# A change to a kernel

A Trainium2 kernel in raw Bass. Each change is traced through the code before it is run; then its result is given, and at the end why.

## The inputs

From the reference program:

~~~python
D_MODEL = 2048
BATCH = 1
SEQ = 256
DEPTH = 1
GRID_W = 64
D_ATTN = D_MODEL // 2
HEAD_DIM = 128
N_ATTN_HEADS = D_ATTN // HEAD_DIM
WIN_R = 8
WIN_C = 16
D_REC = D_MODEL - D_ATTN
REC_BLOCKS = 8
REC_BLOCK_W = D_REC // REC_BLOCKS
CONV_W = 4
C_RG = 8.0
D_IN_PROJ = 3 * D_ATTN + 2 * D_REC
D_FF = -(-8 * D_MODEL // (3 * 256)) * 256
D_PLE = 256
EPS = 1e-6
NEG_INF = -1e9
GLA_HEADS = 4
GLA_DK = 64
GLA_DV = 128
GLA_GATE_RANK = 16
GLA_TAU = 16.0
GLA_CHUNK = 64
DIL_HEADS = 12
DIL_PATTERNS = ((128, 1), (512, 4), (2048, 16))
ROPE_THETA = 500000.0
ROPE_DIM = HEAD_DIM // 4
MASK_VALUE = -1e30
PEER_HEADS = 8
PEER_NKEYS = 128
PEER_NEXPERTS = PEER_NKEYS * PEER_NKEYS
PEER_QDIM = 256
PEER_TOPK = 16
PEER_TOKEN_BLOCK = 128
GLA_QK_W = GLA_HEADS * GLA_DK
GLA_V_W = GLA_HEADS * GLA_DV
DIL_W = DIL_HEADS * HEAD_DIM
MIX_W = GLA_V_W + DIL_W
IN_SPLITS = (GLA_QK_W, GLA_QK_W, GLA_V_W, GLA_GATE_RANK, GLA_GATE_RANK, GLA_V_W, DIL_W, DIL_W, DIL_W)
IN_W = sum(IN_SPLITS)
def setup_inputs(seed=0):
    out = dict(first_inputs(seed))
    for name, value in second_inputs(seed + 1).items():
        if name != "x":
            out[name + "_2"] = value
    return out
def setup_inputs(seed=0):
    import zlib
    import numpy as np
    out = dict(_drawn_inputs(seed))
    spreads = {}
    factors = {'rpb': 4.123,
     'b_rg_a': 8.0,
     'b_rg_i': 8.0,
     'g_attn_out': 3.862,
     'g_rec_out': 3.746,
     'g_mix_post': 2.938,
     'g_ffn_pre': 3.043,
     'g_ffn_post': 3.99,
     'g_ple_pre': 7.586,
     'g_ple_post': 4.067,
     'norm1_g_2': 5.567,
     'gla_up_f_2': 3.262,
     'gla_bias_f_2': 6.991,
     'gla_up_b_2': 3.577,
     'gla_bias_b_2': 7.076,
     'gla_out_g_2': 25.692,
     'q_norm_g_2': 8.0,
     'k_norm_g_2': 8.0,
     'norm2_g_2': 33.68}
    for name, (base, spread) in spreads.items():
        noise = np.random.default_rng([zlib.crc32(name.encode()), seed]).standard_normal(out[name].shape)
        drawn = base * np.exp(spread * noise) if base else spread * noise
        out[name] = jnp.asarray(drawn.astype(out[name].dtype))
    for name, factor in factors.items():
        out[name] = (out[name] * factor).astype(out[name].dtype)
    return out
~~~

## The kernel

This version passes the check below. Parts that the changes do not touch are left out, as marked.

~~~python
import numpy as np
import concourse.bass as bass
from concourse import mybir
from contextlib import ExitStack
F32 = mybir.dt.float32
F32R = mybir.dt.float32r
U32 = mybir.dt.uint32
BF16 = mybir.dt.bfloat16
ALU = mybir.AluOpType
ACT = mybir.ActivationFunctionType
AX = mybir.AxisListType
P = 128
# ... lines 13 to 30 left out
STAGES = [("in1", 80), ("out1", 32), ("ffn", 176), ("down", 88), ("gate", 36), ("in2", 96),
          ("out2", 32), ("query", 32), ("peer_down", 256), ("peer_up", 256)]
ROUND0, _n = {}, 0
for _name, _pieces in STAGES:
    ROUND0[_name] = _n // 4
# ... lines 36 to 38 left out
def after(name, pieces):
    return 4 * ROUND0[name] + pieces
# ... lines 41 to 53 left out
def shape_constants():
# ... lines 55 to 69 left out
    key, query = lane[:, None], lane[None, :]
    put("causal", np.stack([same & (key <= query), same & (key > query)], 1))
# ... lines 72 to 81 left out
def build(nc, stream, cols, cons, band, dil, x, rpb, w_gates, gains, p_t, w_gd, up_fb,
          qk_gain, qk_cols, sub_keys, spill, side_acts, out):
    ctx = ExitStack()
    with ctx:
# ... lines 86 to 99 left out
        i_t, j_t = (place(n, [P, T], 1024 * k) for k, n in enumerate(("i_t", "j_t")))
# ... lines 101 to 110 left out
        xh, xl = xx[:, :, 0, :], xx[:, :, 1, :]
# ... lines 112 to 124 left out
        ident_2 = cons_sb[:, 0:P // 2].bitcast(BF16)
        def st(i, n=1):
            return small[:, i:i + n]
        ps = ctx.enter_context(nc.psum_tensor("ps", [P, 8, 512], F32))
# ... lines 129 to 133 left out
        dch, ach = sem("dve_chain"), sem("act_chain")
# ... lines 135 to 168 left out
        gate_summed, up_summed, down_summed = (sem(n) for n in (
            "gate_summed", "up_summed", "down_summed"))
# ... lines 171 to 323 left out
        UP0 = ROUND0["peer_up"]
# ... lines 325 to 340 left out
        GATE0 = 48
# ... lines 342 to 345 left out
        def gated_before(j):
            return 0 if j < GATE0 else HOTS * min(2 * (j - GATE0) + 1, GROUPS)
        hx_end = place("hx_end", [P, TT, PIECE], X_AT + 8192)
        class Chain:
            def __init__(self, eng, s):
                self.eng, self.s, self.n, self.reg, self.per, self.k = eng, s, 0, None, 0, 0
            def value(self):
                return self.n if self.reg is None else self.reg * self.per + (self.n + self.k)
            def inc(self, ins):
                if self.reg is None:
# ... lines 356 to 388 left out
        def _(sp):
# ... lines 390 to 405 left out
            with sp.Fori(1, UP0) as i:
# ... lines 407 to 410 left out
            def up_load(u):
                if u < 4:
                    sp.wait_ge(lo_done[u], UP0 * 2)
                elif u == 4:
                    sp.wait_ge(gated_done, GROUPS)
                    sp.wait_ge(unit_used, after("peer_down", 2 * (GATE0 + GROUPS // 2) + 8))
# ... lines 417 to 444 left out
        def _(pool):
# ... lines 446 to 459 left out
            with pool.Fori(1, UP0) as i:
# ... lines 461 to 497 left out
        def _(act):
# ... lines 499 to 515 left out
            def x_split(n, gain, *kbs):
                for kb in kbs:
                    act.wait_ge(tr_done, 16 * n + kb + 1)
                    nc.scalar.activation(xh[:, kb, :], tr_slot(kb % 8), ACT.Copy,
# ... lines 520 to 543 left out
            def norm(n, gain, following):
                r0 = ROUND0[following]
# ... lines 546 to 620 left out
            def attend(n0, heads, slots, times):
                s_sb, p_sb_, pt = slots
                def exps(h):
                    n = n0 + h
                    act.wait_ge(at_m, n + 1)
                    for qt in range(TT):
                        if times is None:
# ... lines 628 to 649 left out
            def mo_split(branch, blocks, r0=None):
                src, to, kb0 = ((xc, xrec[:, :, 0, :], 8), (attn_t, xh, 0))[branch]
                for n in blocks:
# ... lines 653 to 655 left out
                    if r0 is not None and n in (3, 5):
# ... lines 657 to 686 left out
            r0 = ROUND0["out1"]
# ... lines 688 to 724 left out
            r0 = ROUND0["out1"]
# ... lines 726 to 731 left out
            take_ahead(ROUND0["ffn"], 0, 1)
# ... lines 733 to 742 left out
            r0 = ROUND0["ffn"]
# ... lines 744 to 760 left out
            with act.Fori(2, FB // 2 - 1) as i:
# ... lines 762 to 766 left out
            r0 = ROUND0["down"]
            for c in range(4):
                with act.Fori(0, 5) as i:
# ... lines 770 to 781 left out
            take_ahead(ROUND0["gate"], 0, 1)
# ... lines 783 to 785 left out
            r0 = ROUND0["gate"]
# ... lines 787 to 826 left out
            take_ahead(ROUND0["in2"], 0, 1)
# ... lines 828 to 897 left out
            for u in range(ATT0 + 4):
                take_hi(ROUND0["in2"] + u // 4, u % 4)
                for f, *a in tasks.get(u, []):
                    f(*a)
            def att_hi(s):
                u = ATT0 + s
                if s < ATT_PIECES:
                    take_hi(ROUND0["in2"] + u // 4, u % 4)
# ... lines 906 to 922 left out
            with act.Fori(4, 8) as i:
                for k in range(4):
                    take_hi(i + ROUND0["out2"], k)
            for c in range(3):
                x_squares(4, c)
            take_ahead(ROUND0["query"], 0, 1)
            x_squares(4, 3)
            x_root(4)
            norm(4, "g_n2", "query")
            for i in range(2, 8):
                for k in range(4):
                    take_hi(ROUND0["query"] + i, k)
# ... lines 935 to 946 left out
            def expert_gelu(j):
# ... lines 948 to 951 left out
                if j < GATE0:
# ... lines 953 to 962 left out
            r0 = ROUND0["peer_down"]
# ... lines 964 to 977 left out
            for i in range(7, GATE0 // 4):
                gelu_rounds(i * 4, i * 2 + r0, 2)
            expert_gelu(GATE0 - 2)
            def hot_rows(m):
                if m:
                    act.wait_ge(gmat_done, m)
                for n in range(HOTS):
                    t = HOTS * m + n
                    chain.inc(nc.scalar.activation(hot_i[:, n, :], iota_act[:], ACT.Abs,
                                                   scale=-1.0, bias=i_t[:, t:t + 1]))
# ... lines 988 to 990 left out
            for k in range(2):
                take_hi(r0 + GATE0 // 2, k)
# ... lines 993 to 997 left out
            for j in range(GATE0, NKEY):
                for half in range(2):
                    m, u = 2 * (j - GATE0) + half, 2 * j + 2 + half
# ... lines 1001 to 1021 left out
            act.wait_ge(act_gated, 128 - GATE0)
# ... lines 1023 to 1041 left out
        def _(dve):
# ... lines 1043 to 1045 left out
            def x_rest(n, gain, *kbs):
                for kb in kbs:
                    dve.wait_ge(x_hi, 16 * BUILD[n] + kb + 1)
                    V.scalar_tensor_tensor(out=xl[:, kb, :], in0=tr_slot(kb % 8),
                                           scalar=col(gain, kb), in1=xh[:, kb, :].bitcast(F32),
                                           op0=ALU.mult, op1=ALU.subtract).then_inc(x_lo, 1)
            def x_scale(n, rows):
# ... lines 1053 to 1060 left out
                if rows is None:
# ... lines 1062 to 1077 left out
            def first_block(name, b):
                if b < 3:
                    dve.wait_ge(first_done, 3 * ("in1", "ffn", "in2", "query").index(name) + b + 1)
# ... lines 1081 to 1125 left out
            def z_step(z, between=()):
# ... lines 1127 to 1144 left out
                for b in between[0:1]:
# ... lines 1146 to 1150 left out
                for b in between[1:2]:
# ... lines 1152 to 1206 left out
            def attend(n0, heads, slots, bias_of, times):
                s_sb, p_sb_, pt = slots
                def first(h):
# ... lines 1210 to 1213 left out
                    if times is None:
# ... lines 1215 to 1229 left out
                def second(h):
# ... lines 1231 to 1233 left out
                    if times is not None:
# ... lines 1235 to 1441 left out
            with dve.Fori(1, FB // 2) as i:
# ... lines 1443 to 1714 left out
            for b in range(KB):
                if b < 4:
                    first_block("query", b)
                else:
                    dve.wait_ge(unit_used, after("query", 2 * b + 2))
# ... lines 1720 to 1816 left out
            V.tensor_copy(i_t[:], ps[:, 4, 0:T])
# ... lines 1818 to 1823 left out
            early_sums(*range(40, GATE0))
# ... lines 1825 to 1841 left out
            def block_sums(j):
                dve.wait_ge(unit_used, after("peer_down", 2 * j + 2))
                if j >= GATE0 + 2:
                    dve.wait_ge(free_a, 66 + j)
                    dve.wait_ge(act_gated, j - 1 - GATE0)
                V.tensor_reduce(expert_sum(j), both_sums(j % 4), AX.X, ALU.add)\
                    .then_inc(down_summed, 1)
            def gate_tokens(m):
                dve.wait_ge(gmat_done, m + 1)
                j = GATE0 + (m + 1) // 2
# ... lines 1852 to 1888 left out
            for b in range(GROUPS // 2):
                block_sums(GATE0 + b)
# ... lines 1891 to 1893 left out
                gate_block(GATE0 + b)
# ... lines 1895 to 1897 left out
            for j in range(GATE0 + GROUPS // 2, NKEY):
# ... lines 1899 to 1925 left out
                    return
                dve.wait_ge(row_used, n)
                V.scalar_tensor_tensor(out=accum(n), in0=rows_in[n % 5][:], scalar=c, in1=accum(n),
                                       op0=ALU.mult, op1=ALU.add).then_inc(row_used, 1)
            def coefs(g):
                dve.wait_ge(got_act[g], 16 * 8)
                f = slice(8 * g, 8 * g + 8)
                link(V.tensor_tensor(coef[:, f], act_q[:, f], gate_q[:, f], ALU.mult))
            def add_rows_sum(half):
                dve.wait_ge(row_used, QT * (half + 1))
                v = hx_end[QT:P, 1, :]
                link(V.tensor_tensor(v, accum(QT * half)[QT:P], v, ALU.add))
                V.tensor_tensor(v, accum(QT * half)[0:QT], v, ALU.add).then_inc(acc_read, 1)
                dve.wait_ge(acc_read, half + 1)
            def add_residual(b, parts=1):
                tt, c = out_part(b)
                v = hx_end[:, tt, c % 2 * NCH:(c % 2 + 1) * NCH]
                if tt:
                    link(V.tensor_tensor(v[0:QT], ps[0:QT, b, :], v[0:QT], ALU.add))
                    V.tensor_tensor(v[0:QT], ps[QT:P, b, :], v[0:QT], ALU.add).then_inc(fin_done, 1)
                    return
                for k in range(parts):
                    f = slice(k * NCH // parts, (k + 1) * NCH // parts)
                    V.tensor_tensor(v[:, f], ps[:, b, f], v[:, f], ALU.add).then_inc(fin_done, 1)
            for k in range(1, 4):
                up_lo(0, k)
            for r in range(1, UPS):
                rows = list(rows_at(r))
                for n in rows:
                    if n < QT and n % 8 == 0:
                        coefs(n // 8)
                if r == 31:
                    dve.wait_ge(got_h, 16)
                    add_rows_sum(0)
                up_lo(r, 1)
                for n in rows[0:1]:
                    add_row(n)
                up_lo(r, 2)
                for n in rows[1:2]:
                    add_row(n)
                up_lo(r, 3)
                for n in rows[2:]:
                    add_row(n)
                if r + 1 < UPS:
                    hidden_lo(r + 1)
                if r == 32:
                    dve.wait_ge(unit_used, after("peer_up", 128))
                    for b in range(4):
                        add_residual(b)
                    chain.wait()
            dve.wait_ge(got_h2, 16)
            add_rows_sum(1)
            for n, b in enumerate((6, 4, 7, 5)):
                dve.wait_ge(bank_done, n + 1)
                add_residual(b, 2 if b == 5 else 1)
        @block.tensor
        def _(pe):
            M = nc.tensor
            def exact(out_ap, a, b, n, start, stop):
                M.matmul(out_ap, a[0], b[0], start=start, stop=False)
                M.matmul(out_ap, a[0], b[1], start=False, stop=False)
                return M.matmul(out_ap, a[1], b[0], start=False, stop=stop)
            def ready(i, k, half):
                pe.wait_ge(lo_done[k], i * 2 + (half + 1))
            def rounded(i, k):
                pe.wait_ge(hi_done, i * 4 + (k + 1))
            def wide(i_, b_, w_h, first):
                M.matmul(ps[:, b_, :], w_h, xx[:, i_].rearrange("p a t -> p (a t)"), start=first,
# ... lines 1994 to 2002 stand in the diff
                        between()
                    rounded(i, k)
                    for four in range(2):
                        for j in range(4 * four, 4 * four + 4):
                            kb = 8 * half + j
                            wide(kb, bank, hi[:, k, j * P:(j + 1) * P], kb == 0)
                            if j % 4 == 0:
                                ready(i, k, four)
                            ins = rest(kb, bank, lo[:, k % 2, j * P:(j + 1) * P], kb == KB - 1)
                        ins.then_inc((half_used, unit_used)[four], 1)
            def turn_for(n, q, meanwhile=None):
                if q:
                    turn(n, range(2 * q + 2, min(2 * q + 4, KB)))
                else:
                    turn(n, range(2))
                if q == 0 and meanwhile:
                    meanwhile()
                pe.wait_ge(x_lo, 16 * BUILD[n] + 2 * q + 2)
            def first_blocks(i, n, rows, freed=0):
                for q in range(7):
                    turn_for(n, q, lambda: keep_busy(2 if n else 5, t_bank(0), cons_sb if n else idle))
                    if q == 0 and freed:
                        pe.wait_ge(free_d, freed)
                    if n or q:
                        rounded(i + q // 4, q % 4)
                    else:
                        pe.wait_ge(first_hi, 1)
                    for j in range(2):
                        if n == 0 and (q, j) == (0, 1):
                            rounded(0, 0)
                        if (q, j) == (0, 1):
                            turn(n, range(2, 4))
                        for b in range(4):
                            f = slice(j * NCH + b * P, j * NCH + (b + 1) * P)
                            wide(2 * q + j, b, hi[:, q % 4, f], (q, j) == (0, 0))
                            if b == 0:
                                ready(i + q // 4, q % 4, j)
                            ins = rest(2 * q + j, b, lo[:, q % 2, f], False)
                        ins.then_inc((half_used, unit_used)[j], 1)
                turn_for(n, 7)
                for j in range(2):
                    ready(i + 1, 3, j)
                for b in range(4):
                    if rows is not None and b == 2:
                        pe.wait_ge(got_const, 16)
                        pe.wait_ge(dg_done, rows + 1)
                        for tt in range(TT):
                            ins = plain(ps[:, 4, tt * P:(tt + 1) * P], ones, dg[:, tt, :], True, True)
                        ins.then_inc(rr_done, 1)
                    fs = [slice(j * NCH + b * P, j * NCH + (b + 1) * P) for j in range(2)]
                    for j in range(2):
                        wide(14 + j, b, hi[:, 3, fs[j]], False)
                        ins = rest(14 + j, b, lo[:, 1, fs[j]], j == 1)
                        if b < 3 and j == 1:
                            ins.then_inc(first_done, 1)
                        elif b == 3:
                            ins.then_inc((half_used, unit_used)[j], 1)
            def n_piece(i, k, pair, kb0, first, last, a=None, in_turn=None, between=None):
                ah, al = a or (xh, xl)
                rounded(i, k)
                for j in range(2):
                    if j and between:
                        between()
                    f = slice(j * NCH, (j + 1) * NCH)
                    def of_rounded(tt):
                        t = slice(tt * P, (tt + 1) * P)
                        M.matmul(ps[:, 2 * pair + tt, :], ah[:, kb0 + j, t], hi[:, k, f],
                                 start=first and j == 0, stop=False)
                        M.matmul(ps[:, 2 * pair + tt, :], al[:, kb0 + j, t], hi[:, k, f],
                                 start=False, stop=False)
                    def of_rest(tt):
                        t = slice(tt * P, (tt + 1) * P)
                        return M.matmul(ps[:, 2 * pair + tt, :], ah[:, kb0 + j, t],
# ... lines 2076 to 2079 left out
                        of_rest(0).then_inc(in_turn, 1)
                        of_rounded(1)
                    else:
                        of_rounded(0)
                        of_rounded(1)
                        ready(i, k, j)
                        of_rest(0)
                    of_rest(1).then_inc((half_used, unit_used)[j], 1)
            def n_chunk(i, pair, norm=None, between=None, at=4):
                for q in range(8):
                    if norm is not None:
                        turn_for(norm, q)
                    if between and q == at:
                        between()
                    n_piece(i + q // 4, q % 4, pair, 2 * q, q == 0, q == 7)
            def turn(n, kbs):
                if n and kbs and kbs[0] < 4:
                    half = kbs[0] // 2
                    for tt in range(TT):
                        if n == 4:
                            pe.wait_ge(*((xn_done, 1) if half else (xn_half, 1)))
                        else:
                            pe.wait_ge(*((h_new, 4 * (n - 1) + 1) if half and tt else
                                         (h_tt, 3 * (n - 1) + 2 * half + tt + 1)))
                        for kb in kbs:
                            ins = M.transpose(tr_slot(kb)[:, tt * P:(tt + 1) * P],
                                              (hx if n < 4 else xn)[:, tt, kb * P:(kb + 1) * P],
                                              ident)
                            if tt:
                                ins.then_inc(tr_done, 1)
                    return
                for kb in kbs:
                    if n == 0 and kb == 0:
                        pe.wait_ge(got_first_x, 16)
                    elif n == 0 and kb == 2:
                        pe.wait_ge(got_x[0], 16)
                    elif kb % 4 == 0:
                        pe.wait_ge(*((got_x[kb // 4], 16) if n == 0 else
                                     (h_new, 4 * (n - 1) + kb // 4 + 1) if n < 4 else
                                     (xn_done, kb // 4 + 1)))
                    src = hx if n < 4 else xn
                    if kb >= 4:
                        pe.wait_ge(x_lo, 16 * BUILD[n] + kb - 3)
                    for tt in range(TT):
                        ins = M.transpose(tr_slot(kb % 8)[:, tt * P:(tt + 1) * P],
                                          src[:, tt, kb * P:(kb + 1) * P], ident)
                    ins.then_inc(tr_done, 1)
            def plain(out_ap, a, b, start, stop, **kw):
                return M.matmul(out_ap, a, b, start=start, stop=stop, **kw)
            def keep_busy(n, to, what=cons_sb):
                for _ in range(n):
                    plain(to, what[:, 0:P], what[:, 0:T], True, True)
            pe.wait_ge(idle_set, 1)
            keep_busy(4, t_bank(0), idle)
            pe.wait_ge(got_ident, 16)
            def gates(g):
                z, which = g // 2, g % 2
                if g == 0:
                    pe.wait_ge(got_wg, 32)
                    pe.wait_ge(conv_done, 8)
                else:
                    pe.wait_ge(tanh_done, 8 * g)
                for n in range(8):
                    ins = plain(ps[:, 4 + n // 2, (n % 2) * T:(n % 2) * T + T],
                                wg[:, 16 * which + 8 * z + n, :], xc[:, n, :], True, True)
                ins.then_inc(gates_done, 1)
            first_blocks(0, 0, 0)
            for b in range(4, 16):
                if b >= 12:
# ... lines 2149 to 2155 stand in the diff
                pe.wait_ge(yg_summed, 6 + 2 * c)
                n_chunk(8 + 2 * c, c)
            def sums(branch):
                pe.wait_ge(mo_sq, branch + 1)
                squares = [sq_sum[:]] if branch else [th_i[:, 1, n, :] for n in range(8)]
                for n, sq in enumerate(squares):
                    ins = plain(ps[:, SUM_BANK[branch], 0:T], ones, sq, n == 0,
                                n == len(squares) - 1)
                ins.then_inc(mo_sum, 1)
            def attend(n0, heads, slots, q_of, k_of, v_of, exp_sem):
                _, p_sb_, pt = slots
                def scores(h):
                    if h >= 2:
                        pe.wait_ge(at_b, n0 + h - 1)
                    for qt in range(TT):
                        ins = plain(ps[:, 4 + h % 2, qt * T:(qt + 1) * T],
                                    q_of(h)[:, qt * P:(qt + 1) * P], k_of(h), True, True)
                    ins.then_inc(at_s, 1)
                def turned(h):
                    pe.wait_ge(at_p, n0 + h + 1)
                    if h:
                        pe.wait_ge(at_c, n0 + h)
                    for kt in range(TT):
                        for qt in range(TT):
                            ins = M.transpose(
                                ps[:, 6, kt * T + qt * P:kt * T + (qt + 1) * P],
                                p_sb_[:, h % 2, qt, kt * P:(kt + 1) * P], ident)
                    ins.then_inc(at_t, 1)
                def heads_out(h):
                    pe.wait_ge(at_c, n0 + h + 1)
                    if h:
                        exp_sem(h)
                    for kt in range(TT):
                        ins = plain(ps[:, 7, 0:T], v_of(h, kt), pt[:, h % 2, kt, :], kt == 0,
                                    kt == TT - 1)
                    ins.then_inc(at_o, 1)
                return scores, turned, heads_out
            pe.wait_ge(tanh_done, 32)
            scores, turned, heads_out = attend(
                0, HEADS1, at1, lambda h: q_t[:, h, :], lambda h: k_t[:, h, :],
# ... lines 2196 to 2202 stand in the diff
                if m == 4:
                    pe.wait_ge(free_d, 14)
                    scores(1)
                    sums(0)
                if m == 5:
                    turned(0)
                if m == 6:
                    heads_out(0)
                    turned(1)
                    pe.wait_ge(free_d, 16)
                    scores(2)
                if m == 7:
                    heads_out(1)
                    turned(2)
                if m >= 8 and m % 2 == 0:
                    pe.wait_ge(free_d, 10 + m)
                    scores(m // 2 - 1)
                    heads_out(m // 2 - 2)
                elif m >= 9:
                    turned((m - 3) // 2)
            def out1_piece(s, q, c):
                if q >= 4:
                    pe.wait_ge(x_lo, 16 + 2 * q - 6)
                    a, kb0 = (xrec[:, :, 0, :], xrec[:, :, 1, :]), 2 * q - 8
                else:
                    a, kb0 = None, 2 * q
                n_piece(ROUND0["out1"] + s // 4, s % 4, c % 2, kb0, s in (0, 1, 16, 24),
                        s + 1 in OUT1_ENDS, a, last_tt if s == 31 else None)
            pe.wait_ge(free_d, 24)
            out1_piece(0, *OUT1[0])
            pe.wait_ge(free_d, 26)
            scores(HEADS1 - 1)
            heads_out(HEADS1 - 2)
            for s in range(1, 3):
                out1_piece(s, *OUT1[s])
            turned(HEADS1 - 1)
            out1_piece(3, *OUT1[3])
            heads_out(HEADS1 - 1)
            out1_piece(4, *OUT1[4])
            out1_piece(5, *OUT1[5])
            pe.wait_ge(at_b, HEADS1)
            sums(1)
            for s in range(6, 16):
                if s == 8:
                    keep_busy(2, t_bank(6))
                if s >= 8:
                    pe.wait_ge(x_lo, 24 + 2 * OUT1[s][0] + 2)
                out1_piece(s, *OUT1[s])
            pe.wait_ge(mo_ms, 2)
            for c in range(2, 4):
                pe.wait_ge(free_d, 26 + c - 1)
                pe.wait_ge(free_a, 8 + c - 1)
                for q in range(8):
                    out1_piece(8 * c + q, q, c)
            r0 = ROUND0["ffn"]
# ... lines 2258 to 2264 stand in the diff
            pe.wait_ge(free_d, 29)
            keep_busy(5, t_bank(0))
            first_blocks(r0, 1, 1, 30)
            with pe.Fori(1, FB // 2) as i:
                ffn_blocks(i)
            r0 = ROUND0["down"]
            def down_chunk(i, c, early=False):
                for q in range(22):
                    if early and q in (0, 21):
                        pe.wait_ge(free_d, 72 if q == 0 else 74)
                    u = 22 * c + q
                    n_piece(i * 11 + (r0 + u // 4), u % 4, c, 2 * q, q == 0, q == 21,
                            (hid_h, hid_l), last_tt if (i, c, q) == (1, 1, 21) else None)
            pe.wait_ge(up_summed, FB - 1)
            down_chunk(0, 0, True)
            pe.wait_ge(up_summed, FB)
            down_chunk(0, 1)
            for c in range(2):
                pe.wait_ge(free_d, 75 + c)
                pe.wait_ge(free_a, 57 + c)
                down_chunk(1, c)
            r0 = ROUND0["gate"]
            def embedding(c, u):
                if c == 0:
                    pe.wait_ge(free_d, 77)
                    pe.wait_ge(free_a, 59)
                    pe.wait_ge(p_lo, 1)
                elif c == 1:
                    pe.wait_ge(x_lo, 16 * BUILD[2] + KB)
                else:
                    pe.wait_ge(ple_free, 2 * c - 2)
                n_piece(r0 + u // 4, u % 4, EMB[c % 2], 0, True, True, (p_h, p_l),
                        emb_tt if c == 3 else None)
            for c in range(4):
                if c < 3:
                    embedding(c, 9 * c)
                if c >= 2:
                    pe.wait_ge(sig_done, 2 * c - 2)
                for q in range(8):
                    u = 9 * c + q + (c < 3)
                    if c == 0:
                        def meanwhile():
                            pe.wait_ge(free_d, 78)
                            keep_busy(2, t_bank(2))
                        turn_for(2, q, meanwhile)
                    n_piece(r0 + u // 4, u % 4, PLE[c % 2], 2 * q, q == 0, q == 7,
                            in_turn=last_tt if (c, q) == (3, 7) else None,
                            between=(lambda: turn(2, range(2, 4))) if (c, q) == (0, 0) else None)
            embedding(3, 35)
            r0 = ROUND0["in2"]
            pe.wait_ge(ple_free, 6)
            keep_busy(7, t_bank(0))
            pe.wait_ge(sig_done, 8)
            first_blocks(r0, 3, 2)
            pe.wait_ge(g_dve, 1)
            pe.wait_ge(rbc_done, 3)
            for kb in range(KB):
                ins = exact(ps[0:32, 4, 0:T], [m[:, kb, :] for m in (wgd_h, wgd_l)],
                            [m[:, kb, :] for m in (xh, xl)], T, kb == 0, kb == KB - 1)
            ins.then_inc(g_pe, 1)
            def decay_inputs():
                pe.wait_ge(g_dve, 2)
                for m in range(4):
                    ins = plain(tr_slot(4 + m), up[:, m * P:(m + 1) * P], gd_t[:], True, True)
                ins.then_inc(g_pe, 1)
            def scores_in_chunks():
                pe.wait_ge(g_dve, 4)
                for d in range(2):
                    for tt in range(TT):
# ... lines 2334 to 2340 left out
            def turn_key_states():
                pe.wait_ge(g_dve, 5)
                for tt in range(TT):
                    for m in range(4):
                        ins = M.transpose(ps[:, 4 + tt, m * P:(m + 1) * P],
# ... lines 2346 to 2356 left out
            def gla_out():
                pe.wait_ge(g_dve, 8)
                for tt in range(TT):
                    for h in range(4):
                        bank, at_ = 4 + 2 * tt + h % 2, (h // 2) * P
                        rows = slice(64 * (h % 2), 64 * (h % 2) + 64)
                        for d in range(2):
                            o = (2 * d + h // 2) * P
                            plain(ps[:, bank, at_:at_ + P], sc_t[:, 2 * tt + h % 2, o:o + P],
                                  va[:, tt, h * P:(h + 1) * P], d == 0, False,
                                  skip_group_check=True)
                        for c in (2 * tt, 2 * tt + 1):
                            for d in range(2):
# ... lines 2370 to 2373 left out
                                ins = plain(ps[half, bank, at_:at_ + P],
# ... lines 2375 to 2378 left out
            def turn_heads(which, group, before, value):
                pe.wait_ge(qk_ready, (0, 3)[which == "k"] + group + 1)
                for j in range(4):
                    h = 4 * group + j
                    if before is not None:
                        pe.wait_ge(before, value + j + 1)
                    for tt in range(TT):
                        ins = M.transpose(qk_slot(which, h)[:, tt * P:(tt + 1) * P],
                                          qk_n[which == "k"][:, tt, h * P:(h + 1) * P], ident)
                    ins.then_inc(k_turned if which == "k" else q_turned, 1)
            def turn_gla():
                pe.wait_ge(g_dve, 11)
                for kb in range(4):
                    pe.wait_ge(q_copied, 4 + kb + 1)
                    for tt in range(TT):
                        ins = M.transpose(tr_slot(kb)[:, tt * P:(tt + 1) * P],
# ... lines 2395 to 2400 left out
            for n in range(9):
                for s_, v_ in zip((free_d, free_a), waits[n]):
                    if v_:
                        pe.wait_ge(s_, v_)
                if n == 8:
                    break
                n_chunk(r0 + 2 + 2 * n, n % 2, between=None if n else decay_inputs, at=1)
                if n in then:
                    then[n]()
            pe.wait_ge(g_dve, 9)
            turns = {0: lambda: turn_heads("k", 0, None, 0),
                     1: lambda: turn_heads("q", 0, k_copied, 0),
                     2: lambda: turn_heads("k", 1, q_copied, 0),
                     3: lambda: turn_heads("q", 1, k_copied, 4),
                     4: turn_gla,
                     5: lambda: turn_heads("q", 2, x_lo, 80),
                     6: lambda: turn_heads("k", 2, q_copied, 8)}
            for q in range(8):
                if q in turns:
                    turns[q]()
                n_piece(r0 + 18 + q // 4, q % 4, 0, 2 * q, q == 0, q == 7)
            def out2_inputs(q):
                if q < 2:
                    return (xg[:, :, 0, :], xg[:, :, 1, :]), 2 * q
                return (xq[:, :, 0, :], xq[:, :, 1, :]), 2 * q - 4
            def out2_piece(i, k, c, q):
                a, kb0 = out2_inputs(q)
                n_piece(i, k, (c + 1) % 2, kb0, q == 0, q == 7, a,
                        last_tt if (c, q) == (3, 7) else None)
            def att_piece(s):
                u = ATT0 + s
                i, k = ROUND0["in2"] + u // 4, u % 4
                if s < 16:
                    if s == 0:
                        pe.wait_ge(free_d, 89)
                        pe.wait_ge(free_a, 67)
                    if s == 8:
                        pe.wait_ge(free_d, 90)
                    q = s % 8
                    n_piece(i, k, (s // 8 + 1) % 2, 2 * q, q == 0, q == 7)
                else:
                    q, c = att_out(s)
                    if q == 0:
                        pe.wait_ge(free_d, 91 + c)
                    pe.wait_ge(x_lo, 80 + 2 * q + 2)
                    out2_piece(i, k, c, q)
            pe.wait_ge(k_copied, HEADS2)
            scores, turned, heads_out = attend(
                HEADS1, HEADS2, at2, lambda h: q_t2[:, h, :], lambda h: k_t2[:, h, :],
                lambda h, kt: vn[:, kt, h * P:(h + 1) * P], lambda h: pe.wait_ge(x_lo, 84 + h))
            scores(0)
            scores(1)
            for s in range(4):
                att_piece(s)
            for h in range(HEADS2):
                turned(h)
                att_piece(4 + 2 * h)
                if h + 2 < HEADS2:
                    scores(h + 2)
                heads_out(h)
                att_piece(5 + 2 * h)
            for s in range(4 + 2 * HEADS2, ATT_PIECES):
                att_piece(s)
            r0 = ROUND0["out2"]
            for c in range(2, 4):
                pe.wait_ge(h_new, 12 + c - 1)
                for q in range(8):
                    out2_piece(r0 + 2 * c + q // 4, q % 4, c, q)
            keep_busy(6, t_bank(4))
            pe.wait_ge(h_new, 16)
# ... lines 2471 to 2477 stand in the diff
                        pe.wait_ge(free_d, 108)
                    ins = plain(ps[:, 4 + r // 4, (r % 4) * P:(r % 4 + 1) * P],
                                qry_t[:, r, tt * P:(tt + 1) * P], keys_t[:, r, :], True, True)
                ins.then_inc(key_scores, 1)
            pe.wait_ge(free_d, 107)
# ... lines 2483 to 2511 stand in the diff
                pe.wait_ge(hot_i_done, m + 1)
                if not isinstance(m, int) or m >= 2:
                    pe.wait_ge(gated_done, m - 1)
                for n in range(HOTS):
                    ins = plain(ps[:, 4 + half, 2 * n * P:2 * (n + 1) * P], hot_i[:, n, :],
                                hot_j[:, n].rearrange("p a j -> p (a j)"), True, True)
# ... lines 2518 to 2531 stand in the diff
                rounded(r + UP0, k)
                l_a, h_a, hl_b = (hg[:, slot, k, n * P:(n + 1) * P] for n in range(3))
                for n in range(2):
                    if first and half == 0:
                        pe.wait_ge(down_summed, 127 + n)
                    elif first and n == 0:
                        pe.wait_ge(acc_read, 1)
                    f = slice(n * NCH, (n + 1) * NCH)
                    w_h, w_l = hi[:, k, f], lo_up(k)[:, f]
                    a, b = (ps[:, 4 * half + 2 * tt + n, :] for tt in range(TT))
                    if last:
                        ready(r + UP0, k, n)
                        M.matmul(b, hl_b, w_h, start=False, stop=False)
                        ins = M.matmul(b, hl_b, w_l, start=False, stop=True)
                        if half:
                            ins.then_inc(bank_done, 1)
                        exact(a, (h_a, l_a), (w_h, w_l), NCH, False, True)\
                            .then_inc(bank_done if half else (half_used, unit_used)[n], 1)
                        continue
                    M.matmul(a, h_a, w_h, start=first, stop=False)
                    M.matmul(a, l_a, w_h, start=False, stop=False)
                    M.matmul(b, hl_b, w_h, start=first, stop=False)
                    ready(r + UP0, k, n)
                    M.matmul(b, hl_b, w_l, start=False, stop=False)
                    M.matmul(a, h_a, w_l, start=False, stop=False)\
                        .then_inc((half_used, unit_used)[n], 1)
            def up_pair(i, half, first=False, last=False):
                for q in range(2):
                    for k in range(4):
                        up_piece(i * 2 + q, q, k, half, first and (q, k) == (0, 0),
                                 last and (q, k) == (1, 3))
            up_pair(0, 0, first=True)
            with pe.Fori(1, 15) as i:
                up_pair(i, 0)
            up_pair(15, 0, last=True)
            up_pair(16, 1, first=True)
            with pe.Fori(17, 31) as i:
                up_pair(i, 1)
            up_pair(31, 1, last=True)
def pieces_t(w, blocks):
    w = w.reshape(2, 8, P, -1, P)[:, :, :, blocks]
    return w.transpose(3, 0, 2, 1, 4).reshape(-1, P, PIECE)
def pieces_first(w, blocks):
    w = w.reshape(8, 2, P, -1, P)[:, :, :, blocks]
    return w.transpose(0, 2, 1, 3, 4).reshape(-1, P, PIECE)
def pieces_n(w, first, chunks):
    w = w[:, first:first + chunks * NCH].reshape(-1, 2, P, chunks, NCH)
    return w.transpose(3, 0, 2, 1, 4).reshape(-1, P, PIECE)
def pieces_two(w):
    w = w[:, 0:2 * NCH].reshape(-1, 2, P, 2, NCH)
    return w.transpose(0, 3, 2, 1, 4).reshape(-1, P, PIECE)
def pieces_in_turn(w, order):
    w = w.reshape(-1, 2, P, 4, NCH).transpose(0, 3, 2, 1, 4)
    return np.stack([w[q, c] for q, c in order]).reshape(-1, P, PIECE)
def lay_out(x, p, g_mix_pre, w_in, rpb, conv_w, conv_b, w_rg_a, b_rg_a, w_rg_i, b_rg_i, lam,
            g_attn_out, g_rec_out, w_out, g_mix_post, g_ffn_pre, w_ffn_gate, w_ffn_up, w_ffn_down,
            g_ffn_post, g_ple_pre, w_ple_gate, w_ple_proj, g_ple_post, norm1_g_2, w_in_2,
            gla_up_f_2, gla_bias_f_2, gla_up_b_2, gla_bias_b_2, gla_out_g_2, q_norm_g_2,
            k_norm_g_2, w_out_2, norm2_g_2, peer_w_query_2, peer_sub_keys_2, peer_down_2,
            peer_up_2):
    c, band, dil = shape_constants()
    win, win2 = w_in[0], w_in_2[0]
    gate_up = np.stack([pieces_t(w_ffn_gate[0], np.arange(FB)).reshape(FB, 2, P, PIECE),
                        pieces_t(w_ffn_up[0], np.arange(FB)).reshape(FB, 2, P, PIECE)], 1)
    rest = np.concatenate([win2[:, 512:1024], win2[:, 1056:]], 1)
    down = peer_down_2[0].reshape(P, NKEY, 2, 8, P).transpose(1, 2, 4, 3, 0)
    up = peer_up_2[0].reshape(P, NKEY, 2, PIECE).transpose(2, 1, 0, 3)
    stream = np.concatenate([
# ... lines 2600 to 2667 left out
~~~

## The check

Each version is built for the chip and then run in the instruction-level simulator with its race detector on. The run must end, and the outputs must be finite and agree with the reference within bounds. A version can fail by a data race, a semaphore race, a deadlock, NaN or inf, wrong values, a read of memory that it has not written, or a refusal by the build. The simulator fills memory that was never written with NaN and refuses most reads of bytes that still belong to an earlier tile. The race detector takes semaphore waits and drains, with what follows from them, as order. Queue order serves between TensorE's matmuls and transposes, except in the row-tile case below; on another engine it does not order a compute instruction's write after an earlier compute instruction's read, whatever the distance. It also counts as data races, when nothing orders them, two engines on one PSUM bank and 32-partition quadrant, reads included; two matmuls from different row tiles of one tiling mode into one bank and quadrant; and two Pool instructions in which different Q7 cores both read or both write the same 16 partitions, the cores being counted from each operand's start partition. A wait on an engine's compute instruction covers its earlier compute instructions. Most reads of SBUF or PSUM bytes last written under another tensor's name are refused, padding included.

## Change 1, to the kernel above

~~~diff
--- before.py
+++ after.py
@@ -1994,9 +1994,9 @@
                          stop=False)
             def rest(i_, b_, w_l, last):
                 return M.matmul(t_bank(b_), w_l, xh[:, i_, :], start=False, stop=last)
-            def t_block(i, k0, bank, short=False, between=None):
-                if short:
-                    M.matmul(ps[:, bank, 0:P], ident_2, ident_2, start=True, stop=True)
+            def t_block(i, k0, bank, short=None, between=None):
+                if short is not None:
+                    M.matmul(ps[:, bank, 0:P], short, short, start=True, stop=True)
                 for half in range(2):
                     k = k0 + half
                     if half and between:
@@ -2149,7 +2149,7 @@
                     pe.wait_ge(yg_summed, b - 11)
                 else:
                     pe.wait_ge(free_d, b - 3)
-                t_block(b // 2, 2 * (b % 2), b % 4, b % 4 == 0)
+                t_block(b // 2, 2 * (b % 2), b % 4, ident_2 if b % 4 == 0 else None)
                 if b in (8, 10, 12, 14):
                     gates((b - 8) // 2)
             for c in range(2):
@@ -2196,7 +2196,7 @@
                 lambda h, kt: v_n[:, kt, h * P:(h + 1) * P], lambda h: pe.wait_ge(at_f, h))
             for m in range(16):
                 pe.wait_ge(free_d, 9 + m // 2 if m < 4 else 10 + m - 3)
-                t_block(12 + m // 2, 2 * (m % 2), m % 4, m % 4 == 0)
+                t_block(12 + m // 2, 2 * (m % 2), m % 4, ident_2 if m % 4 == 0 else None)
                 if m == 3:
                     pe.wait_ge(free_d, 12)
                     scores(0)
@@ -2258,7 +2258,7 @@
             def ffn_blocks(i):
                 for s in range(2):
                     pe.wait_ge(gate_raw, i * 2 + (s - 1))
-                    t_block(i * 2 + (r0 + s), 0, 2 * s, s == 0)
+                    t_block(i * 2 + (r0 + s), 0, 2 * s, ident_2 if s == 0 else None)
                     pe.wait_ge(up_summed, i * 2 + (s - 1))
                     t_block(i * 2 + (r0 + s), 2, 2 * s + 1)
             pe.wait_ge(free_a, 11)
@@ -2471,7 +2471,7 @@
             first_blocks(ROUND0["query"], 4, None)
             for b in range(4, KB):
                 pe.wait_ge(free_d, 92 + b - 3)
-                t_block(ROUND0["query"] + b // 2, 2 * (b % 2), b % 4, b % 4 == 0)
+                t_block(ROUND0["query"] + b // 2, 2 * (b % 2), b % 4, ident_2 if b % 4 == 0 else None)
             def scores_of_keys(tt):
                 for r in range(16):
                     if (tt, r) == (0, 15):
@@ -2483,29 +2483,31 @@
             pe.wait_ge(got_keys, 32)
             scores_of_keys(0)
             r0 = ROUND0["peer_down"]
-            def down_blocks(i, gates_at=None, short=True):
+            x_2 = xh[:, 0, 0:P // 2].bitcast(BF16)
+            def down_blocks(i, gates_at=None, shorts=()):
                 for j in range(4):
                     pe.wait_ge(down_summed, i * 4 + (j - 3))
-                    t_block(i * 2 + (r0 + j // 2), 2 * (j % 2), j, short and j == 0,
+                    t_block(i * 2 + (r0 + j // 2), 2 * (j % 2), j, x_2 if j in shorts else None,
                             (lambda j=j: gates_at(i, j, 0)) if gates_at else None)
                     if gates_at:
                         gates_at(i, j, 1)
             for j in range(4):
-                t_block(r0 + j // 2, 2 * (j % 2), j, j == 0)
+                t_block(r0 + j // 2, 2 * (j % 2), j, ident_2 if j == 0 else None)
             with pe.Fori(1, 3) as i:
-                down_blocks(i, None, False)
+                down_blocks(i)
             pe.wait_ge(lists_read, 16)
             scores_of_keys(1)
-            with pe.Fori(3, 10) as i:
-                down_blocks(i)
+            down_blocks(3, None, (0, 3))
+            with pe.Fori(4, 10) as i:
+                down_blocks(i, None, (0,))
             pe.wait_ge(route_ready, 1)
             for k in range(3):
                 for tt in range(TT):
                     ins = M.transpose(ps[:, 4 + k, tt * P:(tt + 1) * P],
                                       route[:, k, tt * P:(tt + 1) * P], ident)
             ins.then_inc(route_turned, 1)
-            with pe.Fori(10, GATE0 // 4) as i:
-                down_blocks(i, None, False)
+            down_blocks(10, None, (1,))
+            down_blocks(11)
             def gates_of(i, j, half):
                 m = i * 8 + (2 * (j - GATE0) + half)
                 pe.wait_ge(hot_done, m + 1)
@@ -2518,14 +2520,13 @@
                 ins.then_inc(gmat_done, 1)
             pe.wait_ge(routed, 1)
             g0 = GATE0 // 4
-            down_blocks(g0, gates_of, False)
+            down_blocks(g0, gates_of, (1,))
             with pe.Fori(g0 + 1, g0 + GROUPS // 8) as i:
-                down_blocks(i, gates_of, False)
+                down_blocks(i, gates_of)
             pe.wait_ge(down_summed, 4 * (g0 + GROUPS // 8) - 3)
-            two = i_t[:, 0:P // 2].bitcast(BF16)
-            M.matmul(ps[:, 0, 0:P], two, two, start=True, stop=True)
+            M.matmul(ps[:, 0, 0:P], x_2, x_2, start=True, stop=True)
             with pe.Fori(g0 + GROUPS // 8, 32) as i:
-                down_blocks(i, None, False)
+                down_blocks(i)
             def up_piece(r, slot, k, half, first=False, last=False):
                 if k == 0:
                     pe.wait_ge(hl_done, r + 1)
~~~

### Trace

**Step 1. Hunks in order.**
- `t_block`: `short` changes from a bool to an operand. The extra matmul on `ps[:, bank, 0:P]` uses it as both stationary and moving operand.
- Calls in the in1 blocks, the `m` loop, `ffn_blocks` and the query blocks: they pass `ident_2` or `None` in place of a bool.
- `down_blocks`: new view `x_2 = xh[:, 0, 0:P // 2].bitcast(BF16)`. `gates_at` stays and `short` becomes `shorts`.
- Schedule: Fori(3,10) becomes block 3 with (0,3) plus Fori(4,10) with (0,). Fori(10,12) becomes block 10 with (1,) plus block 11. Group g0 takes (1,).
- The lone matmul on bank 0 takes `x_2` instead of `i_t`'s bits, and `two` disappears.

**Step 2. The bool-to-operand calls.**
`b % 4 == 0` selected `ident_2` before, and `ident_2 if b % 4 == 0 else None` selects it now. In `ffn_blocks`, s = 0 gives `ident_2`. The second call there, `t_block(..., 2, 2 * s + 1)`, passes nothing and gets None. The test is `is not None`, so no array is evaluated as a truth value. The first four down blocks keep `ident_2` at j == 0. These calls emit the same instructions as before.

**Step 3. Trip counts.**
GATE0 = 48, so GATE0 // 4 = 12. The old groups were 0, then 1..2, 3..9, 10..11, 12 and onward. The new ones are 0, 1..2, 3, 4..9, 10, 11, 12 and onward. Nothing is skipped or doubled.

With a Python int i = 3, `pe.wait_ge(down_summed, i * 4 + (j - 3))` gives 9, 10, 11, 12. With i = 4 it gives 13..16, and with i = 10 it gives 38..41. `rounded(i, k)` and `ready` are plain arithmetic on either kind of i. The piece counters `half_used` and `unit_used` are incremented only after the real matmuls, so every count is kept. No wait can lose its producer.

**Step 4. Bank reuse by the extra matmuls.**
Could the new write on bank 3 in group 3 meet a VectorE read? The wait before it is down_summed >= 12. `early_sums` increments once per block, so 12 means blocks 0..11 are summed. Block 11 was the previous user of bank 3. For bank 1 in group 10 the wait is 39, and blocks 0..38 include block 37, the previous user. For bank 1 in group 12 the wait is 12*4 + 1 - 3 = 46, which covers blocks 0..45, and block 45 is on bank 1. The extra matmul follows its wait in program order in all three. The earlier reductions of `early_sums` are left out; the printed wait values are those that protect the real `wide` writes to the same banks.

Gate matmuls go to `4 + half`, so bank 1 does not touch them. The lone matmul still follows `down_summed, 4 * (g0 + GROUPS // 8) - 3`, as block 0 of the next group needs.

**Step 5. Does the extra result survive in PSUM?**
`wide(kb, bank, ..., kb == 0)` starts with start=True over `ps[:, b_, :]`, all 512 columns. By the Trainium skill's PSUM page, such a first matmul clears the bits and overwrites the data, so whatever the extra matmul left in columns 0..127 is replaced. TensorE matmuls complete in program order. The value cannot reach the block sums, so wrong values by that path are excluded.

**Step 6. Who writes the bytes of `x_2`, and when?**
`x_split` writes `xh[:, kb, :]` on ScalarE. `x_rest` waits on x_hi before reading it and increments x_lo. PE in `turn_for(4, 0)` waits `x_lo, 16 * BUILD[n] + 2`, so block 0 of xh is complete before the query blocks, and therefore before peer_down. Every t_block of peer_down reads `xh[:, i_, :]` through `rest`, so no rewrite can take place until the last group. The name stays xh/xx. There is no race and no unwritten read.

**Step 7. Operand legality.**
`xh[:, 0, 0:64]` is 64 four-byte elements with unit step, 256 bytes, and becomes 128 bf16 per partition. Stationary is 128 by 128 and moving is 128 columns, inside one bank. Both operands are the same dtype in SBUF. This matches the shape of `ident_2`.

**Step 8. What values do those bits hold?**
`ident_2` and `i_t` were tame here: i_t is compared with an iota and holds whole numbers whose fp32 low halves are zero. `xh` is different. It is the rounded high part of a normalised activation, and `xh[:, kb, :].bitcast(F32)` in `x_rest` shows that it is stored as a 4-byte value with a remainder taken from it. Half of the bf16 elements of `x_2` are the low 16 bits of such words.

If the high part keeps about 11 explicit mantissa bits, the low 12 bits are zero and bits 15..12 are arbitrary mantissa bits. Read as bf16, bit 15 is the sign and bits 14..12 are the top three exponent bits. The exponent fields are then 0, 32, 64, 96, 128, 160, 192 or 224. Field 192 is 2^65 and field 224 is 2^97. The exact rounding width is not printed. With more kept bits the range widens, up to field 255, which is inf or NaN already in the operand.

**Step 9. The product.**
The matmul computes `x_2.T @ x_2`. A diagonal entry of a low-half column is a sum of 128 squares. About a quarter of the words carry field 192 or 224, giving squares of 2^130 or 2^194, both above the fp32 maximum near 2^128. So essentially every low-half diagonal entry is inf. Off the diagonal, products of both signs are above the fp32 maximum too.

This first happens in group 3 at bank 0, in `down_blocks(3, None, (0, 3))`, and repeats on every later short.

**Step 10. Is it harmless because it is overwritten?**
Step 5 says that no consumer sees it. The check, however, counts NaN or inf that turns up on the way. A matmul output full of inf in PSUM is such an occurrence on every schedule. Whether the simulator tests a matmul's result when it is written, or only data that a later instruction reads, is not shown. The Trainium skill does not say. This remains the one open point.

**Step 11. Weighing.**
Counts, waits, banks, shapes and ownership all close. The only finding is the reinterpretation of activation bits as bf16, which overflows fp32 with near certainty and independently of timing. If intermediate results are inspected, the run stops in the first short with `x_2`. If not, the overwrite by `wide` with start=True makes the version correct. The forecast leans to non-finite values on the way, with a substantial chance of a pass.

Verdict before the run: it produces NaN or inf (chance of passing: 42 in 100).

### Result

The version passed the check. It also gave the right result on a Trainium2 chip.

## Why change 1 passed

A near version failed with a data race:

~~~text
RaceCondition: Single-core race (core 0)
READ(cons_sb_49) without proper synchronization with prior op WRITE(i_t_54) which is DVE instruction #1345, but this READ is only synchronized with DVE instructions through #1335.
Prior Instruction I-8949 : DVE TensorCopy wait:S[dve_chain]>=579 out=[dt.float32@i_t_54_set:[[256, 128], [1, 256]]] in=[dt.float32@ps_set+2048:[[4096, 128], [1, 256]]] 
[cut]
~~~

From that version to this one (the hunks that bear on the fault; 5 others are left out):

~~~diff
--- before.py
+++ after.py
@@ -1995,7 +1995,7 @@
             def rest(i_, b_, w_l, last):
                 return M.matmul(t_bank(b_), w_l, xh[:, i_, :], start=False, stop=last)
-            def t_block(i, k0, bank, short=False, between=None):
-                if short:
-                    M.matmul(ps[:, bank, 0:P], ident_2, ident_2, start=True, stop=True)
+            def t_block(i, k0, bank, short=None, between=None):
+                if short is not None:
+                    M.matmul(ps[:, bank, 0:P], short, short, start=True, stop=True)
                 for half in range(2):
                     k = k0 + half
@@ -2484,13 +2484,14 @@
             scores_of_keys(0)
             r0 = ROUND0["peer_down"]
+            x_2 = xh[:, 0, 0:P // 2].bitcast(BF16)
             def down_blocks(i, gates_at=None, shorts=()):
                 for j in range(4):
                     pe.wait_ge(down_summed, i * 4 + (j - 3))
-                    t_block(i * 2 + (r0 + j // 2), 2 * (j % 2), j, j in shorts,
+                    t_block(i * 2 + (r0 + j // 2), 2 * (j % 2), j, x_2 if j in shorts else None,
                             (lambda j=j: gates_at(i, j, 0)) if gates_at else None)
                     if gates_at:
                         gates_at(i, j, 1)
             for j in range(4):
-                t_block(r0 + j // 2, 2 * (j % 2), j, j == 0)
+                t_block(r0 + j // 2, 2 * (j % 2), j, ident_2 if j == 0 else None)
             with pe.Fori(1, 3) as i:
                 down_blocks(i)
~~~

The easiest place to break was the operand of the added matmul in `down_blocks`. The near version's `t_block` multiplied `ident_2` by itself wherever `j in shorts`. `ident_2` is a view of `cons_sb`, and the message sets a READ of `cons_sb` against a WRITE of `i_t`, so the two names share bytes. The write is the DVE TensorCopy from bank 4, `V.tensor_copy(i_t[:], ps[:, 4, 0:T])`.

The message does not name the reader. It is likely the short in `down_blocks(10, None, (1,))`, the first after the `route` transposes. The read was synchronized only with DVE instructions through #1335, not #1345. A wait on the copy would order the accesses but would leave `i_t` data in place of the identity.

In the kernel before the change, the groups from 10 on passed `short` as False, and the lone matmul read `i_t` under its own name.

Here `x_2 if j in shorts else None` reads `xh[:, 0, 0:P // 2]`. `turn_for` waits on `x_lo` for that block before `first_blocks` uses it, and `rest` still reads `xh` through the last group. The product's values do not matter: `wide(..., kb == 0)` restarts the whole bank. By the Trainium skill's PSUM page a first matmul overwrites whatever is there, and matmuls complete in program order. The sharing comes from the message.

The trace in hindsight. Step 10 went wrong: "A matmul output full of inf in PSUM is such an occurrence on every schedule." It assumed that scratch data nobody reads is judged. The check as printed asks that "the outputs must be finite", and step 5 had already shown that `wide` with start=True overwrites the scratch before any reduction. That should have carried the verdict as far as the product goes; it does not settle the operand's own bits, which step 8 left open. Step 9's overflow also rests on a kept-bit width that is not printed. Whether inf arose at all is not known; the pass shows only that it was not a failure.

Two counts are wrong. In step 3, `i * 4 + (j - 3)` for i = 10 gives 37..40, not 38..41. In step 4, group 10 with j = 1 waits for 38, which covers blocks 0..37, not 39. Block 37 is still covered, so the bank finding stands.

Step 6 closed the ownership of `x_2` correctly. No step asked why the late shorts leave `ident_2`. The old code's switch to `two = i_t[...]` hinted at it.

To carry over. When a dummy matmul is moved later or given a new operand, check that the operand's bytes still belong to that name at each new position. Judge its product by whether a start=True matmul overwrites it before any read.
